# A change to a kernel

A Trainium2 kernel in Tile. Each change is traced through the code before it is run; then its result is given, and at the end why.

## The inputs

From the reference program:

~~~python
D_MODEL = 1024
BATCH = 1
SEQ = 256
DEPTH = 2
N_MIXERS = 2
N_A_LAYERS = (DEPTH + 1) // 2
N_B_LAYERS = DEPTH // 2
GLA_HEADS = 4
GLA_DK = (D_MODEL // 2) // GLA_HEADS
GLA_DV = D_MODEL // GLA_HEADS
GLA_GATE_RANK = 16
GLA_GATE_NORM = 16.0
GLA_CHUNK = 64
GLA_QK = GLA_HEADS * GLA_DK
GLA_V = GLA_HEADS * GLA_DV
GLA_IN = 2 * GLA_QK + 2 * GLA_V + 2 * GLA_GATE_RANK
DIFF_HEADS = 8
DIFF_DH = D_MODEL // DIFF_HEADS // 2
DIFF_QK = DIFF_HEADS * 2 * DIFF_DH
DIFF_V = DIFF_HEADS * 2 * DIFF_DH
DIFF_IN = 2 * DIFF_QK + DIFF_V
Q_BLOCK = 128
REL_BUCKETS = 32
REL_MAX_DIST = 128
D_FF = 2816
EPS = 1e-6
kernel_name = "hybrid_gla_diffattn_macaron_encoder"
_drawn_inputs = setup_inputs
def setup_inputs(seed: int = 0) -> dict:
    key = jax.random.key(seed)
    ks = jax.random.split(key, 16)
    f32 = jnp.float32
    nrm = lambda k, shape, s: jax.random.normal(k, shape, f32) * s
    return {
        "x": nrm(ks[0], (BATCH, SEQ, D_MODEL), 1.0),
        "norm_g": 1.0 + nrm(ks[1], (DEPTH, 3, D_MODEL), 0.02),
        "ffn_w_gu": nrm(ks[2], (DEPTH, 2, D_MODEL, 2 * D_FF), D_MODEL ** -0.5),
        "ffn_w_down": nrm(ks[3], (DEPTH, 2, D_FF, D_MODEL), D_FF ** -0.5),
        "gla_w_in": nrm(ks[4], (N_A_LAYERS, D_MODEL, GLA_IN), D_MODEL ** -0.5),
        "gla_w_gate2": nrm(ks[5], (N_A_LAYERS, 2, GLA_GATE_RANK, GLA_QK), GLA_GATE_RANK ** -0.5),
        "gla_b_gate": nrm(ks[6], (N_A_LAYERS, 2, GLA_QK), 0.1),
        "gla_o_norm_g": 1.0 + nrm(ks[7], (N_A_LAYERS, GLA_DV), 0.02),
        "gla_w_out": nrm(ks[8], (N_A_LAYERS, GLA_V, D_MODEL), GLA_V ** -0.5),
        "diff_w_in": nrm(ks[9], (N_B_LAYERS, D_MODEL, DIFF_IN), D_MODEL ** -0.5),
        "diff_qk_norm_g": 1.0 + nrm(ks[10], (N_B_LAYERS, 2, DIFF_DH), 0.02),
        "diff_lambda": nrm(ks[11], (N_B_LAYERS, 4, DIFF_DH), 0.1),
        "diff_subln_g": 1.0 + nrm(ks[12], (N_B_LAYERS, 2 * DIFF_DH), 0.02),
        "diff_w_out": nrm(ks[13], (N_B_LAYERS, DIFF_V, D_MODEL), DIFF_V ** -0.5),
        "rel_bias_table": nrm(ks[14], (REL_BUCKETS, DIFF_HEADS), 0.5),
    }
def setup_inputs(seed=0):
    import zlib
    import numpy as np
    out = dict(_drawn_inputs(seed))
    spreads = {}
    factors = {'gla_o_norm_g': 4.221, 'diff_qk_norm_g': 4.228, 'diff_subln_g': 6.63}
    for name, (base, spread) in spreads.items():
        noise = np.random.default_rng([zlib.crc32(name.encode()), seed]).standard_normal(out[name].shape)
        drawn = base * np.exp(spread * noise) if base else spread * noise
        out[name] = __import__('jax').numpy.asarray(drawn.astype(out[name].dtype))
    for name, factor in factors.items():
        out[name] = (out[name] * factor).astype(out[name].dtype)
    return out
~~~

## The kernel

This version passes the check below.

~~~python
import math
from contextlib import ExitStack
import numpy as np
import concourse.bass as bass
import concourse.tile as tile
from concourse import mybir
from concourse._compat import with_exitstack
F32 = mybir.dt.float32
FR = mybir.dt.float32r
I32 = mybir.dt.int32
AF = mybir.ActivationFunctionType
ALU = mybir.AluOpType
AX = mybir.AxisListType
P = 128
T = 256
D = 1024
KD = D // P
FF = 2816
NFB = FF // P
EPS = 1e-6
GH, DK, DV = 4, 128, 256
DH = 8
LAM_INIT = 0.8 - 0.6 * math.exp(-0.3)
LEVELS = (64, 32, 16, 8, 4, 2, 1)
CW = 256
N_STAGE = 3
N_W = 4
LOOK_DMA = 5
LOOK_SPLIT = 2
def weight_plan(w):
    plan = []
    def cols(a, start, width=CW):
        plan.append((a[:, start : start + width], KD, width))
    def ffn(i, j):
        gu, down = w["ffn_w_gu"][i, j], w["ffn_w_down"][i, j]
        for c in range(FF // CW):
            cols(gu, c * CW)
            cols(gu, FF + c * CW)
        for dc in range(D // CW):
            for k0 in range(0, NFB, KD):
                n = min(KD, NFB - k0)
                plan.append((down[k0 * P : (k0 + n) * P, dc * CW : (dc + 1) * CW], n, CW))
    ffn(0, 0)
    gla = w["gla_w_in"][0]
    cols(gla, gla.shape[1] - P, P)
    for c in (0, 2, 1, 3, 4, 5, 6, 7, 8, 9, 10, 11):
        cols(gla, c * CW)
    for c in range(4):
        cols(w["gla_w_out"][0], c * CW)
    ffn(0, 1)
    ffn(1, 0)
    for c in (0, 4, 1, 5, 2, 6, 3, 7, 8, 9, 10, 11):
        cols(w["diff_w_in"][0], c * CW)
    for c in range(4):
        cols(w["diff_w_out"][0], c * CW)
    ffn(1, 1)
    return plan
@with_exitstack
def trunk(ctx: ExitStack, tc: tile.TileContext, ins, out):
    nc = tc.nc
    mm = nc.tensor.matmul
    const = ctx.enter_context(tc.tile_pool(name="const", bufs=1))
    stage = ctx.enter_context(tc.tile_pool(name="stage", bufs=N_STAGE))
    wpool = ctx.enter_context(tc.tile_pool(name="wpool", bufs=N_W))
    xpool = ctx.enter_context(tc.tile_pool(name="xpool", bufs=1))
    ev = ctx.enter_context(tc.tile_pool(name="ev", bufs=2))
    small = ctx.enter_context(tc.tile_pool(name="small", bufs=2))
    psA = ctx.enter_context(tc.tile_pool(name="psA", bufs=6, space=bass.MemoryType.PSUM))
    psB = ctx.enter_context(tc.tile_pool(name="psB", bufs=2, space=bass.MemoryType.PSUM))
    dram = ctx.enter_context(tc.tile_pool(name="dram", bufs=1, space=bass.MemoryType.DRAM))
    plan = weight_plan(ins)
    staged, split = {}, {}
    state = {"dma": 0, "split": 0, "use": 0}
    def prefetch(n):
        while state["dma"] < min(len(plan), n + LOOK_DMA + 1):
            i = state["dma"]
            src, nk, width = plan[i]
            t = stage.tile([P, KD, CW], F32, tag="stage", name=f"stage{i}")
            nc.sync.dma_start(t[:, :nk, :width], src.rearrange("(k p) n -> p k n", p=P))
            staged[i] = t
            state["dma"] += 1
    def split_weights(n):
        while state["split"] < min(len(plan), n + LOOK_SPLIT + 1):
            i = state["split"]
            _, nk, width = plan[i]
            t = staged.pop(i)
            w = wpool.tile([P, KD, 2, CW], FR, tag="w", name=f"w{i}")
            step = 2 if i < 2 else 4
            for k0 in range(0, nk, step):
                ks = slice(k0, min(k0 + step, nk))
                nc.scalar.activation(w[:, ks, 0, :width], t[:, ks, :width], AF.Copy)
                nc.vector.tensor_tensor(
                    out=w[:, ks, 1, :width], in0=t[:, ks, :width],
                    in1=w[:, ks, 0, :width].bitcast(F32), op=ALU.subtract,
                )
            split[i] = w
            state["split"] += 1
    def next_weights():
        n = state["use"]
        state["use"] += 1
        prefetch(n)
        split_weights(n)
        return split.pop(n)
    def mm1(ps, w, ms, act, k, first, last):
        mm(ps, lhsT=w[:, k, 0, ms], rhs=act[:, k, 0, :], start=first, stop=False)
        mm(ps, lhsT=w[:, k, 0, ms], rhs=act[:, k, 1, :], start=False, stop=False)
        mm(ps, lhsT=w[:, k, 1, ms], rhs=act[:, k, 0, :], start=False, stop=last)
    def project1(w, act, name):
        ps = psA.tile([P, 2, T], F32, tag="A", name=name)
        for b in range(2):
            for k in range(KD):
                mm1(ps[:, b, :], w, slice(b * P, (b + 1) * P), act, k, k == 0, k == KD - 1)
        return ps
    def mm3(ps, w, ms, act, k, first, last, wk=None):
        wk = k if wk is None else wk
        mm(ps, lhsT=w[:, wk, 0, ms], rhs=act[:, k, :, :], start=first, stop=False)
        mm(ps[:, 0:T], lhsT=w[:, wk, 1, ms], rhs=act[:, k, 0, :], start=False, stop=last)
    def project(w, act, name):
        banks = []
        for b in range(2):
            ps = psA.tile([P, 512], F32, tag="A", name=f"{name}_{b}")
            for k in range(KD):
                mm3(ps, w, slice(b * P, (b + 1) * P), act, k, k == 0, k == KD - 1)
            banks.append(ps)
        return banks
    def project_tok(w, act, name):
        ps = psA.tile([P, 2, CW], F32, tag="A", name=name)
        for t in range(2):
            ts_ = slice(t * P, (t + 1) * P)
            for k in range(KD):
                mm(ps[:, t, :], lhsT=act[:, k, 0, ts_], rhs=w[:, k, 0, :], start=k == 0, stop=False)
                mm(ps[:, t, :], lhsT=act[:, k, 0, ts_], rhs=w[:, k, 1, :], start=False, stop=False)
                mm(ps[:, t, :], lhsT=act[:, k, 1, ts_], rhs=w[:, k, 0, :], start=False, stop=k == KD - 1)
        return ps
    def join(banks, out_t):
        h = ev.tile([P, 2, T], F32, tag="half", name="half")
        for b, ps in enumerate(banks):
            nc.scalar.copy(h[:, b, :], ps[:, T:512])
            nc.vector.tensor_tensor(out=out_t[:, b, :], in0=ps[:, 0:T], in1=h[:, b, :], op=ALU.add)
    def rsqrt(v, shape, name):
        y = small.tile(shape, F32, tag=f"rs_y{shape[1]}", name=f"{name}_y")
        t = small.tile(shape, F32, tag=f"rs_t{shape[1]}", name=f"{name}_t")
        nc.vector.tensor_scalar(out=t.bitcast(I32), in0=v.bitcast(I32), scalar1=1, scalar2=None, op0=ALU.logical_shift_right)
        nc.vector.tensor_scalar(out=y.bitcast(I32), in0=t.bitcast(I32), scalar1=-1.0, scalar2=float(0x5F3759DF), op0=ALU.mult, op1=ALU.add)
        for _ in range(3):
            nc.vector.scalar_tensor_tensor(out=t, in0=y, scalar=-0.5, in1=y, op0=ALU.mult, op1=ALU.mult)
            nc.vector.tensor_tensor(out=t, in0=t, in1=v, op=ALU.mult)
            nc.vector.scalar_tensor_tensor(out=y, in0=t, scalar=1.5, in1=y, op0=ALU.add, op1=ALU.mult)
        return y
    cst = const.tile([P, 2 * P + 8], F32, name="cst")
    warm = const.tile([P, 1], F32, name="warm")
    nc.vector.memset(warm, 0.0)
    nc.scalar.activation(warm, warm, AF.Silu)
    nc.scalar.dma_start(cst, ins["c_mats"])
    ident = cst[:, 0:P]
    tri = cst[:, P : 2 * P]
    inv_d, inv_dv, inv_dh2, sel64 = (cst[:, 2 * P + a : 2 * P + b] for a, b in ((0, 1), (1, 2), (2, 3), (4, 6)))
    NG = 48
    rows = const.tile([NG, P], F32, name="rows")
    nc.scalar.dma_start(rows, ins["norm_g"].rearrange("l s (k p) -> (l s k) p", p=P))
    par = const.tile([P, NG], F32, name="par")
    par2 = const.tile([P, 5], F32, name="par2")
    def load_params():
        rows2 = const.tile([5, P], F32, name="rows2")
        nc.sync.dma_start(rows2[0:2, :], ins["gla_o_norm_g"].rearrange("o (k p) -> (o k) p", p=P))
        nc.sync.dma_start(rows2[2:3, :], ins["diff_subln_g"])
        for i in range(2):
            for j in range(2):
                nc.sync.dma_start(rows2[3 + i : 4 + i, j * 64 : (j + 1) * 64], ins["diff_qk_norm_g"][0, i : i + 1, :])
        pst = psB.tile([P, 512], F32, tag="B", name="ps_rows2")
        nc.tensor.transpose(out=pst[:, 0:5], in_=rows2, identity=ident[0:5, 0:5])
        nc.scalar.copy(par2, pst[:, 0:5])
    x = xpool.tile([P, KD, T], F32, tag="x", name="x")
    class Norm:
        def __init__(self, idx):
            self.idx = idx
            self.x2 = xpool.tile([P, KD, 2, T], FR, tag="x2", name=f"x2_{idx}")
            self.acc = ev.tile([P, T], F32, tag="acc", name=f"acc{idx}")
        def block(self, d):
            self.split(d, x[:, d, :])
            self.square(d)
        def split(self, d, src):
            g = par[:, self.idx * KD + d : self.idx * KD + d + 1]
            nc.scalar.activation(self.x2[:, d, 0, :], src, AF.Copy, scale=g)
            nc.vector.scalar_tensor_tensor(
                out=self.x2[:, d, 1, :], in0=src, scalar=g,
                in1=self.x2[:, d, 0, :].bitcast(F32), op0=ALU.mult, op1=ALU.subtract,
            )
        def square(self, d):
            if d == 0:
                nc.scalar.activation(self.acc, x[:, d, :], AF.Square)
            else:
                sq = ev.tile([P, T], F32, tag="sq", name="sq")
                nc.scalar.activation(sq, x[:, d, :], AF.Square)
                nc.vector.tensor_tensor(out=self.acc, in0=self.acc, in1=sq, op=ALU.add)
        def finish(self):
            self.stats()
            self.spread()
        def stats(self):
            ps = psB.tile([P, 512], F32, tag="B", name=f"ps_ms{self.idx}")
            for t in range(2):
                mm(ps[:, t : t + 1], lhsT=self.acc[:, t * P : (t + 1) * P], rhs=inv_d, start=True, stop=True)
            self.var = small.tile([P, 2], F32, tag="var", name=f"var{self.idx}")
            nc.vector.tensor_scalar(out=self.var, in0=ps[:, 0:2], scalar1=EPS, scalar2=None, op0=ALU.add)
            self.r = rsqrt(self.var, [P, 2], f"r{self.idx}")
        def spread(self):
            ps = psB.tile([P, 512], F32, tag="B", name=f"ps_r{self.idx}")
            for t in range(2):
                mm(ps[:, t * P : (t + 1) * P], lhsT=self.r[:, t : t + 1].broadcast_to([P, P]), rhs=ident, start=True, stop=True)
            self.rb = ev.tile([P, 1, T], F32, tag="rb", name=f"rb{self.idx}")
            nc.scalar.copy(self.rb, ps[:, None, 0:T])
            self.rb2 = self.rb.broadcast_to([P, 2, T])
    def down(act, nk, coef, norm):
        for dc in range(D // CW):
            banks = [psA.tile([P, 512], F32, tag="A", name=f"ps_d{dc}_{b}") for b in range(2)]
            for k0 in range(0, nk, KD):
                w = next_weights()
                n = min(KD, nk - k0)
                for b in range(2):
                    for k in range(n):
                        mm3(banks[b], w, slice(b * P, (b + 1) * P), act, k0 + k, k0 + k == 0, k0 + k == nk - 1, wk=k)
            finish_block(banks, dc, coef, norm)
    def finish_block(banks, dc, coef, norm):
        for b, ps in enumerate(banks):
            d = 2 * dc + b
            for h in range(ps.shape[1] // T):
                nc.vector.scalar_tensor_tensor(
                    out=x[:, d, :], in0=ps[:, h * T : (h + 1) * T], scalar=coef,
                    in1=x[:, d, :], op0=ALU.mult, op1=ALU.add,
                )
            if norm is not None:
                norm.block(d)
        if norm is None:
            store(dc)
    def out_proj(act, norm, parts, late):
        held = []
        for dc in range(2):
            banks = [psA.tile([P, T], F32, tag="A", name=f"ps_w{dc}_{b}") for b in range(2)]
            held.append((banks, next_weights()))
        def slices(banks, w, ks):
            for b in range(2):
                for k in ks:
                    mm1(banks[b], w, slice(b * P, (b + 1) * P), act, k, k == 0, k == KD - 1)
        for n, ks in enumerate(parts):
            for dc in range(2):
                slices(*held[dc], ks)
                if n == len(parts) - 1:
                    finish_block(held[dc][0], dc, 1.0, norm)
            if n < len(late):
                late[n]()
        for dc in range(2, 4):
            ps = psA.tile([P, 2, T], F32, tag="A", name=f"ps_w{dc}")
            banks = [ps[:, b, :] for b in range(2)]
            slices(banks, next_weights(), range(KD))
            finish_block(banks, dc, 1.0, norm)
    def store(dc):
        ps = psB.tile([P, 512], F32, tag="B", name=f"ps_o{dc}")
        for t in range(2):
            for b in range(2):
                nc.tensor.transpose(
                    out=ps[:, t * T + b * P : t * T + (b + 1) * P],
                    in_=x[:, 2 * dc + b, t * P : (t + 1) * P], identity=ident,
                )
        o = ev.tile([P, 2, T], F32, tag="half", name="o_tm")
        nc.scalar.copy(o, ps.rearrange("p (t c) -> p t c", t=2))
        nc.sync.dma_start(out[0].rearrange("(t p) c -> p t c", p=P)[:, :, dc * CW : (dc + 1) * CW], o)
    def first_norm():
        n = Norm(0)
        with ExitStack() as xctx:
            xp = xctx.enter_context(tc.tile_pool(name="xin", bufs=1))
            x_tm = xp.tile([P, 2, D], F32, name="x_tm")
            for t in range(2):
                nc.sync.dma_start(x_tm[:, t, :], ins["x"][0, t * P : (t + 1) * P, :])
            prefetch(0)
            pst = psB.tile([P, 512], F32, tag="B", name="ps_rows")
            nc.tensor.transpose(out=pst[:, 0:NG], in_=rows, identity=ident[0:NG, 0:NG])
            nc.scalar.copy(par, pst[:, 0:NG])
            tiles = []
            for kp in range(KD // 2):
                tiles.append(psA.tile([P, 512], F32, tag="A", name=f"ps_x{kp}"))
            for t in range(2):
                for k in range(KD):
                    nc.tensor.transpose(
                        out=tiles[k // 2][:, (k % 2) * T + t * P : (k % 2) * T + (t + 1) * P],
                        in_=x_tm[:, t, k * P : (k + 1) * P], identity=ident,
                    )
            for k in range(KD):
                n.split(k, tiles[k // 2][:, (k % 2) * T : (k % 2 + 1) * T])
            split_weights(0 - LOOK_SPLIT)
            for kp in range(KD // 2):
                nc.vector.tensor_copy(x[:, 2 * kp : 2 * kp + 2, :], tiles[kp].rearrange("p (k t) -> p k t", k=2))
            for k in range(KD):
                n.square(k)
        return n
    def ffn(norm, nxt, first=False):
        with ExitStack() as fctx:
            fp = fctx.enter_context(tc.tile_pool(name="ffn", bufs=2))
            a2 = fp.tile([P, NFB, 2, T], FR, tag="a2", name="a2", bufs=1)
            for c in range(FF // CW):
                if first and c == 3:
                    load_params()
                    relative_bias()
                pg = project(next_weights(), norm.x2, f"ps_g{c}")
                if c == 0:
                    norm.finish()
                gate = fp.tile([P, 2, T], F32, tag="gate", name="gate")
                join(pg, gate)
                nc.vector.tensor_tensor(out=gate, in0=gate, in1=norm.rb2, op=ALU.mult)
                sg = fp.tile([P, 2, T], F32, tag="sg", name="sg")
                nc.scalar.activation(sg, gate, AF.Silu)
                nc.vector.tensor_tensor(out=sg, in0=sg, in1=norm.rb2, op=ALU.mult)
                pu = project(next_weights(), norm.x2, f"ps_u{c}")
                up = fp.tile([P, 2, T], F32, tag="up", name="up")
                join(pu, up)
                nc.vector.tensor_tensor(out=up, in0=up, in1=sg, op=ALU.mult)
                cs = slice(2 * c, 2 * c + 2)
                nc.scalar.activation(a2[:, cs, 0, :], up, AF.Copy)
                nc.vector.tensor_tensor(out=a2[:, cs, 1, :], in0=up, in1=a2[:, cs, 0, :].bitcast(F32), op=ALU.subtract)
            n2 = Norm(nxt) if nxt is not None else None
            down(a2, NFB, 0.5, n2)
        return n2
    def gla(norm, nxt):
        QK = KD // 2
        with ExitStack() as gctx:
            gp = gctx.enter_context(tc.tile_pool(name="gla", bufs=1))
            w2g = gp.tile([P, 2, GH * DK], F32, name="w2g")
            nc.gpsimd.memset(w2g[64:128], 0.0)
            for d in range(2):
                nc.sync.dma_start(w2g[96 + 16 * d : 112 + 16 * d, d, :], ins["gla_w_gate2"][0, d])
                nc.sync.dma_start(w2g[64:65, d, :], ins["gla_b_gate"][0, d : d + 1, :])
            masks = gp.tile([P, len(LEVELS), P], I32, name="masks")
            nc.sync.dma_start(masks, ins["c_masks"])
            qk = gp.tile([P, 2, 8, P], F32, name="qk")
            sd = gp.tile([P, 2, GH, P], F32, name="sd")
            sx = gp.tile([P, 2, GH, P], F32, name="sx")
            v_tm = gp.tile([P, 2, GH * DV], F32, name="v_tm")
            g_tm = gp.tile([P, 2, GH * DV], F32, name="g_tm")
            with tc.tile_pool(name="glb", bufs=2) as lp:
                lr = lp.tile([P, T], F32, tag="lr", name="lr", bufs=1)
                w = next_weights()
                ps = psB.tile([P, 512], F32, tag="B", name="ps_lr")
                for k in range(KD):
                    mm1(ps[:, 0:T], w, slice(0, P), norm.x2, k, k == 0, k == KD - 1)
                norm.stats()
                def qk_block(i):
                    is_k, hp = i % 2, i // 2
                    pq = project1(next_weights(), norm.x2, f"ps_qk{i}")
                    if i == 0:
                        norm.spread()
                    dst = qk[:, is_k, 4 * hp : 4 * hp + 4, :].rearrange("p (h t) c -> p h (t c)", t=2)
                    if is_k:
                        nc.vector.tensor_tensor(out=dst, in0=pq, in1=norm.rb2, op=ALU.mult)
                    else:
                        nc.vector.scalar_tensor_tensor(out=dst, in0=pq, scalar=DK ** -0.5, in1=norm.rb2, op0=ALU.mult, op1=ALU.mult)
                def v_block(c):
                    pv = project_tok(next_weights(), norm.x2, f"ps_v{c}")
                    for t in range(2):
                        nc.scalar.activation(v_tm[:, t, c * CW : (c + 1) * CW], pv[:, t, :], AF.Copy, scale=norm.r[:, t : t + 1])
                def g_block(c):
                    pg = project_tok(next_weights(), norm.x2, f"ps_gg{c}")
                    for t in range(2):
                        nc.scalar.activation(g_tm[:, t, c * CW : (c + 1) * CW], pg[:, t, :], AF.Copy, scale=norm.r[:, t : t + 1])
                qk_block(0)
                nc.gpsimd.memset(lr[64:96], 1.0)
                nc.vector.tensor_tensor(out=lr[96:128], in0=ps[96:128, 0:T], in1=norm.rb[96:128, 0, :], op=ALU.mult)
                qk_block(1)
                pre = [lp.tile([P, 8, P + 1], F32, tag="pre", name=f"pre{d}") for d in range(2)]
                la = lp.tile([P, 4, 512], F32, tag="la", name="la", bufs=1)
                z = []
                for j in range(4):
                    t, d = divmod(j, 2)
                    ps = psA.tile([P, 512], F32, tag="A", name=f"ps_z{t}_{d}")
                    mm(ps, lhsT=lr[64:128, t * P : (t + 1) * P], rhs=w2g[64:128, d, :], start=True, stop=True)
                    z.append(ps)
                    nc.scalar.activation(la[:, j, :], ps, AF.Abs)
                nc.scalar.activation(la, la, AF.Exp, scale=-1.0)
                nc.scalar.activation(la, la, AF.Ln, bias=1.0)
                for j in range(4):
                    nc.vector.scalar_tensor_tensor(out=la[:, j, :], in0=z[j], scalar=0.0, in1=la[:, j, :], op0=ALU.min, op1=ALU.subtract)
                qk_block(2)
                qk_block(3)
                for gh in range(2):
                    for d in range(2):
                        if gh == 0:
                            nc.gpsimd.memset(pre[d][:, :, 0:1], 0.0)
                        ps = psA.tile([P, 4, P], F32, tag="A", name=f"ps_p{d}_{gh}")
                        for g in range(4):
                            hh = 2 * gh + g // 2
                            mm(ps[:, g, :], lhsT=la[:, 2 * (g % 2) + d, hh * P : (hh + 1) * P], rhs=tri, start=True, stop=True)
                        nc.scalar.copy(pre[d][:, 4 * gh : 4 * gh + 4, 1 : P + 1], ps)
                def scores(pairs, name, cross=False):
                    banks = []
                    for t in range(2):
                        ps = psA.tile([P, GH, P], F32, tag="A", name=f"{name}_{t}")
                        for hh in range(GH):
                            (q, k), b = pairs[hh // 2], hh % 2
                            mm(ps[:, hh, :], lhsT=k[:, 2 * b + t, :],
                               rhs=q[:, 2 * b + (1 - t if cross else t), :], start=True, stop=True)
                        banks.append(ps)
                    return banks
                def decayed(level, hp):
                    gs = slice(4 * hp, 4 * hp + 4)
                    pf, pb = pre[0][:, gs], pre[1][:, gs]
                    a = lp.tile([P, 2, 4, P], F32, tag="arg", name=f"arg{level}_{hp}")
                    if level == P:
                        av = a.rearrange("p q (h t) c -> p q h t c", t=2)
                        f4, b4 = (z.rearrange("p (h t) c -> p h t c", t=2) for z in (pf, pb))
                        bm = b4[:, :, 0, P : P + 1].broadcast_to([P, 2, P])
                        fm = f4[:, :, 0, P : P + 1].broadcast_to([P, 2, P])
                        nc.vector.tensor_tensor(out=av[:, 0, :, 0, :], in0=bm, in1=b4[:, :, 0, 0:P], op=ALU.subtract)
                        nc.vector.tensor_tensor(out=av[:, 1, :, 0, :], in0=fm, in1=f4[:, :, 0, 1 : P + 1], op=ALU.subtract)
                        nc.scalar.activation(av[:, :, :, 0, :], av[:, :, :, 0, :], AF.Exp)
                        nc.scalar.activation(av[:, 0, :, 1, :], f4[:, :, 1, 1 : P + 1], AF.Exp)
                        nc.scalar.activation(av[:, 1, :, 1, :], b4[:, :, 1, 0:P], AF.Exp)
                    else:
                        s, n = level, P // (2 * level)
                        def v4(z):
                            return z.rearrange("p g (n w) -> p g n w", w=2 * s)
                        f0, f1, b0 = v4(pf[:, :, 0:P]), v4(pf[:, :, 1 : P + 1]), v4(pb[:, :, 0:P])
                        fm = f0[:, :, :, s : s + 1].broadcast_to([P, 4, n, s])
                        bm = b0[:, :, :, s : s + 1].broadcast_to([P, 4, n, s])
                        aq, ak = v4(a[:, 0]), v4(a[:, 1])
                        lo, hi = slice(0, s), slice(s, 2 * s)
                        subs = [(aq[:, :, :, hi], f1[:, :, :, hi], fm), (aq[:, :, :, lo], bm, b0[:, :, :, lo])]
                        if s > 1:
                            subs += [(ak[:, :, :, lo], fm, f1[:, :, :, lo]), (ak[:, :, :, hi], b0[:, :, :, hi], bm)]
                        for o, i0, i1 in subs:
                            nc.vector.tensor_tensor(out=o, in0=i0, in1=i1, op=ALU.subtract)
                        n = 1 if s == 1 else 2
                        nc.scalar.activation(a[:, 0:n], a[:, 0:n], AF.Exp)
                    m = lp.tile([P, 2, 4, P], F32, tag="qkd", name=f"qkd{level}_{hp}")
                    if level == 1:
                        nc.vector.tensor_tensor(out=m[:, 0], in0=a[:, 0], in1=qk[:, 0, gs], op=ALU.mult)
                        return m[:, 0], qk[:, 1, gs]
                    nc.vector.tensor_tensor(out=m, in0=a, in1=qk[:, :, gs], op=ALU.mult)
                    return m[:, 0], m[:, 1]
                fill = [lambda c=c: v_block(c) for c in range(4)] + [lambda c=c: g_block(c) for c in range(4)]
                ps = scores([(qk[:, 0, gs], qk[:, 1, gs]) for gs in (slice(0, 4), slice(4, 8))], "ps_s0")
                for t in range(2):
                    nc.scalar.copy(sd[:, t], ps[t])
                for li, s in enumerate(LEVELS):
                    ms = [decayed(s, hp) for hp in range(2)]
                    if len(fill) > 1:
                        fill.pop(0)()
                    ps = scores(ms, f"ps_s{s}")
                    for t in range(2):
                        nc.vector.copy_predicated(sd[:, t], masks[:, li : li + 1, :].broadcast_to([P, GH, P]), ps[t])
                ps = scores([decayed(P, hp) for hp in range(2)], "ps_sx", cross=True)
                for t in range(2):
                    nc.scalar.copy(sx[:, t], ps[t])
                g_last = fill.pop(0)
                assert not fill
            with tc.tile_pool(name="glc", bufs=2) as op_:
                o2 = op_.tile([P, KD, 2, T], FR, name="o2", bufs=1)
                o = op_.tile([P, GH, 2, T], F32, name="o", bufs=1)
                held, tot = {}, {}
                def attend(hp):
                    tot[hp] = small.tile([P, 4], F32, tag="otot", name="otot")
                    for b in range(2):
                        hh = 2 * hp + b
                        ps = held[hh] = psA.tile([P, 2, DV], F32, tag="A", name=f"ps_av{hh}")
                        vs = slice(hh * DV, (hh + 1) * DV)
                        for it in range(2):
                            mm(ps[:, it, :], lhsT=sd[:, it, hh, :], rhs=v_tm[:, it, vs], start=True, stop=False)
                            mm(ps[:, it, :], lhsT=sx[:, 1 - it, hh, :], rhs=v_tm[:, 1 - it, vs], start=False, stop=True)
                        for it in range(2):
                            sq = op_.tile([P, DV], F32, tag="osq", name="osq")
                            nc.scalar.activation(sq, ps[:, it, :], AF.Square, accum_out=tot[hp][:, 2 * b + it : 2 * b + it + 1])
                def gate(hp):
                    gs = g_tm[:, :, 2 * hp * DV : 2 * (hp + 1) * DV]
                    nc.scalar.activation(gs, gs, AF.Silu)
                def normalize(hp):
                    var = small.tile([P, 4], F32, tag="ovar", name="ovar")
                    nc.vector.tensor_scalar(out=var, in0=tot[hp], scalar1=1.0 / DV, scalar2=EPS, op0=ALU.mult, op1=ALU.add)
                    ro = rsqrt(var, [P, 4], "ro")
                    for b in range(2):
                        hh = 2 * hp + b
                        for t in range(2):
                            nc.vector.scalar_tensor_tensor(
                                out=o[:, hh, t, :], in0=held[hh][:, t, :], scalar=ro[:, 2 * b + t : 2 * b + t + 1],
                                in1=g_tm[:, t, hh * DV : (hh + 1) * DV], op0=ALU.mult, op1=ALU.mult,
                            )
                        ps = psB.tile([P, 2, T], F32, tag="B", name=f"ps_oT{hh}")
                        for v in range(2):
                            for t in range(2):
                                nc.tensor.transpose(out=ps[:, v, t * P : (t + 1) * P], in_=o[:, hh, t, v * P : (v + 1) * P], identity=ident)
                        for v in range(2):
                            og = par2[:, v : v + 1]
                            nc.scalar.activation(o2[:, 2 * hh + v, 0, :], ps[:, v, :], AF.Copy, scale=og)
                            nc.vector.scalar_tensor_tensor(
                                out=o2[:, 2 * hh + v, 1, :], in0=ps[:, v, :], scalar=og,
                                in1=o2[:, 2 * hh + v, 0, :].bitcast(F32), op0=ALU.mult, op1=ALU.subtract,
                            )
                gate(0)
                attend(0)
                g_last()
                normalize(0)
                gate(1)
                attend(1)
                n2 = Norm(nxt)
                out_proj(o2, n2, [range(0, 4), range(4, 8)], [lambda: normalize(1)])
        return n2
    frel_d = dram.tile([DH, 2 * T - 1], F32, name="frel_d")
    def relative_bias():
        with tc.tile_pool(name="rel", bufs=1) as rp:
            tab = rp.tile([32, DH], F32, name="tab")
            nc.scalar.dma_start(tab, ins["rel_bias_table"])
            oh = rp.tile([32, 512], F32, name="oh")
            nc.scalar.dma_start(oh, ins["c_buckets"])
            ps = psB.tile([P, 512], F32, tag="B", name="ps_rel")
            mm(ps[0:DH, :], lhsT=tab, rhs=oh, start=True, stop=True)
            f = rp.tile([DH, 512], F32, name="f")
            nc.scalar.copy(f, ps[0:DH, :])
            nc.scalar.dma_start(frel_d, f[:, 0 : 2 * T - 1])
    def diff(norm, nxt):
        with ExitStack() as octx:
            dp = octx.enter_context(tc.tile_pool(name="dif", bufs=1))
            lamv = dp.tile([P, 4, 64], F32, name="lamv")
            nc.sync.dma_start(lamv, ins["diff_lambda"][0].rearrange("a b -> (a b)").partition_broadcast(P))
            lp_ = small.tile([P, 2, 64], F32, tag="lamp", name="lamp", bufs=1)
            lam4 = lamv.rearrange("p (a b) d -> p a b d", b=2)
            nc.vector.tensor_tensor(out=lp_, in0=lam4[:, :, 0, :], in1=lam4[:, :, 1, :], op=ALU.mult)
            le = small.tile([P, 2], F32, tag="lame", name="lame", bufs=1)
            nc.vector.tensor_reduce(out=le, in_=lp_, axis=AX.X, op=ALU.add)
            nc.scalar.activation(le, le, AF.Exp)
            nlam = small.tile([P, 1], F32, tag="nlam", name="nlam", bufs=1)
            nc.vector.tensor_tensor(out=nlam, in0=le[:, 1:2], in1=le[:, 0:1], op=ALU.subtract)
            nc.vector.tensor_scalar(out=nlam, in0=nlam, scalar1=-LAM_INIT, scalar2=None, op0=ALU.add)
            gqk = small.tile([P, 1], F32, tag="gqk", name="gqk", bufs=1)
            nc.vector.scalar_tensor_tensor(out=gqk, in0=par2[:, 3:4], scalar=0.125, in1=par2[:, 4:5], op0=ALU.mult, op1=ALU.mult)
            gsub = small.tile([P, 1], F32, tag="gsub", name="gsub", bufs=1)
            nc.vector.tensor_scalar(out=gsub, in0=par2[:, 2:3], scalar1=1.0 - LAM_INIT, scalar2=None, op0=ALU.mult)
            evx = small.tile([P, 2], F32, tag="evx", name="evx", bufs=1)
            o2 = dp.tile([P, KD, 2, T], FR, name="do2")
            d2 = octx.enter_context(tc.tile_pool(name="dif2", bufs=2))
            raw, tot, qkx, qkn, bias, sc, v_tm, dT = {}, {}, {}, {}, {}, {}, {}, {}
            def qk_block(hp, i):
                pq = raw[hp, i] = project_tok(next_weights(), norm.x2, f"ps_dqk{hp}_{i}")
                if hp == 0 and i == 0:
                    norm.stats()
                    nc.vector.tensor_scalar(out=evx, in0=norm.var, scalar1=EPS, scalar2=None, op0=ALU.mult)
                if i == 0:
                    tot[hp] = small.tile([P, 2, 2, 4], F32, tag="dtot", name=f"dtot{hp}")
                sq = d2.tile([P, 2, CW], F32, tag="dsq", name="dsq", bufs=3)
                nc.scalar.activation(sq, pq, AF.Square)
                nc.vector.tensor_reduce(out=tot[hp][:, i], in_=sq.rearrange("p t (g d) -> p t g d", d=64), axis=AX.X, op=ALU.add)
            def qk_stats(hp):
                bias[hp] = d2.tile([P, 2, 2, T], F32, tag="bias", name=f"bias{hp}")
                for qt in range(2):
                    src = bass.AP(frel_d.tensor, frel_d.offset + 2 * hp * (2 * T - 1) + P * qt, [[1, P], [2 * T - 1, 2], [1, T]])
                    nc.sync.dma_start(bias[hp][:, qt], src)
                for t in range(2):
                    nc.vector.tensor_scalar(out=tot[hp][:, :, t, :], in0=tot[hp][:, :, t, :], scalar1=1.0 / 64, scalar2=evx[:, t : t + 1], op0=ALU.mult, op1=ALU.add)
                r = rsqrt(tot[hp].rearrange("p i t g -> p (i t g)"), [P, 16], "dr").rearrange("p (i t g) -> p i t g", i=2, t=2)
                qkx[hp] = d2.tile([P, 2, 2, CW], F32, tag="qkx", name=f"qkx{hp}")
                for i in range(2):
                    v4 = [z.rearrange("p t (g d) -> p t g d", d=64) for z in (qkx[hp][:, i], raw.pop((hp, i)))]
                    nc.vector.tensor_tensor(out=v4[0], in0=v4[1], in1=r[:, i, :, :, None].broadcast_to([P, 2, 4, 64]), op=ALU.mult)
            def qk_norm(hp):
                qkn[hp] = d2.tile([P, 2, 2, T], F32, tag="qkn", name=f"qkn{hp}")
                for i in range(2):
                    ps = psB.tile([P, 2, T], F32, tag="B", name=f"ps_f{hp}_{i}")
                    for b in range(2):
                        for t in range(2):
                            nc.tensor.transpose(out=ps[:, b, t * P : (t + 1) * P], in_=qkx[hp][:, i, t, b * P : (b + 1) * P], identity=ident)
                    if i == 0:
                        nc.scalar.copy(qkn[hp][:, 0, :, ::-1], ps)
                    else:
                        nc.scalar.activation(qkn[hp][:, 1], ps, AF.Copy, scale=gqk)
            def softmax(hp, b):
                hd = 2 * hp + b
                ps = [psA.tile([P, 512], F32, tag="A", name=f"ps_sc{hd}_{c}") for c in range(2)]
                for qt in range(2):
                    for c in range(2):
                        rs = slice(64 * c, 64 * c + 64)
                        mm(ps[c][:, qt * T : (qt + 1) * T], lhsT=qkn[hp][rs, 0, b, qt * P : (qt + 1) * P], rhs=qkn[hp][rs, 1, b, :], start=True, stop=True)
                s = sc[hd] = d2.tile([P, 2, 2, T], F32, tag="s", name=f"s{hd}")
                mx = small.tile([P, 4], F32, tag="mx", name="mx")
                sm = small.tile([P, 4], F32, tag="sm", name="sm")
                for c in range(2):
                    for qt in range(2):
                        nc.vector.tensor_tensor_reduce(
                            out=s[:, c, qt, :], in0=ps[c][:, qt * T : (qt + 1) * T], in1=bias[hp][:, qt, b, :], scale=1.0,
                            scalar=-3.0e38, op0=ALU.add, op1=ALU.max, accum_out=mx[:, 2 * c + qt : 2 * c + qt + 1],
                        )
                nc.vector.tensor_scalar(out=mx, in0=mx, scalar1=-1.0, scalar2=None, op0=ALU.mult)
                for c in range(2):
                    for qt in range(2):
                        j = 2 * c + qt
                        nc.scalar.activation(s[:, c, qt, :], s[:, c, qt, :], AF.Exp, bias=mx[:, j : j + 1], accum_out=sm[:, j : j + 1])
                nc.vector.reciprocal(out=sm, in_=sm)
                nc.vector.tensor_scalar(out=sm[:, 2:4], in0=sm[:, 2:4], scalar1=nlam, scalar2=None, op0=ALU.mult)
                for qt in range(2):
                    nc.vector.tensor_scalar(out=s[:, 0, qt, :], in0=s[:, 0, qt, :], scalar1=sm[:, qt : qt + 1], scalar2=None, op0=ALU.mult)
                    nc.vector.scalar_tensor_tensor(out=s[:, 0, qt, :], in0=s[:, 1, qt, :], scalar=sm[:, 2 + qt : 3 + qt], in1=s[:, 0, qt, :], op0=ALU.mult, op1=ALU.add)
            def flip(hp):
                dT[hp] = d2.tile([P, 2, 2, T], F32, tag="dT", name=f"dT{hp}", bufs=3)
                for b in range(2):
                    hd = 2 * hp + b
                    s = sc.pop(hd)
                    pT = psB.tile([P, 512], F32, tag="B", name=f"ps_T{hd}")
                    for kt in range(2):
                        for qt in range(2):
                            nc.tensor.transpose(out=pT[:, kt * T + qt * P : kt * T + (qt + 1) * P], in_=s[:, 0, qt, kt * P : (kt + 1) * P], identity=ident)
                    nc.scalar.copy(dT[hp][:, b], pT.rearrange("p (k q) -> p k q", k=2))
            def v_block(c):
                pv = project_tok(next_weights(), norm.x2, f"ps_dv{c}")
                v_tm[c] = d2.tile([P, 2, CW], F32, tag="v", name="dv_tm")
                for t in range(2):
                    nc.scalar.activation(v_tm[c][:, t, :], pv[:, t, :], AF.Copy, scale=norm.r[:, t : t + 1])
            def attend(c):
                po = psA.tile([P, 2, 2, P], F32, tag="A", name=f"ps_do{c}")
                dtot = small.tile([P, 4], F32, tag="dotot", name="dotot")
                for b in range(2):
                    for qt in range(2):
                        for kt in range(2):
                            mm(po[:, b, qt, :], lhsT=dT[c][:, b, kt, qt * P : (qt + 1) * P], rhs=v_tm[c][:, kt, b * P : (b + 1) * P], start=kt == 0, stop=kt == 1)
                for b in range(2):
                    for qt in range(2):
                        sq = d2.tile([P, P], F32, tag="dosq", name="dosq")
                        nc.scalar.activation(sq, po[:, b, qt, :], AF.Square, accum_out=dtot[:, 2 * b + qt : 2 * b + qt + 1])
                nc.vector.tensor_scalar(out=dtot, in0=dtot, scalar1=1.0 / P, scalar2=EPS, op0=ALU.mult, op1=ALU.add)
                ro = rsqrt(dtot, [P, 4], "dro")
                o = d2.tile([P, 4, P], F32, tag="dsq", name="do", bufs=3)
                nc.vector.tensor_tensor(out=o, in0=po.rearrange("p b q d -> p (b q) d"), in1=ro[:, :, None].broadcast_to([P, 4, P]), op=ALU.mult)
                ps = psB.tile([P, 2, T], F32, tag="B", name=f"ps_doT{c}")
                for b in range(2):
                    for qt in range(2):
                        nc.tensor.transpose(out=ps[:, b, qt * P : (qt + 1) * P], in_=o[:, 2 * b + qt, :], identity=ident)
                hs = slice(2 * c, 2 * c + 2)
                nc.scalar.activation(o2[:, hs, 0, ::-1], ps, AF.Copy, scale=gsub)
                nc.vector.scalar_tensor_tensor(
                    out=o2[:, hs, 1, ::-1], in0=ps, scalar=gsub, in1=o2[:, hs, 0, ::-1].bitcast(F32),
                    op0=ALU.mult, op1=ALU.subtract,
                )
            qk_block(0, 0)
            qk_block(0, 1)
            qk_block(1, 0)
            qk_stats(0)
            for hp in range(4):
                if hp < 3:
                    qk_block(hp + 1, 1)
                else:
                    v_block(1)
                qk_norm(hp)
                if hp > 0:
                    flip(hp - 1)
                softmax(hp, 0)
                if hp < 2:
                    qk_block(hp + 2, 0)
                elif hp == 2:
                    v_block(0)
                else:
                    attend(0)
                    v_block(2)
                softmax(hp, 1)
                if hp < 3:
                    qk_stats(hp + 1)
            attend(1)
            v_block(3)
            flip(3)
            attend(2)
            n2 = Norm(nxt)
            out_proj(o2, n2, [range(0, 4), range(4, 6), range(6, 8)], [lambda: attend(3)])
        return n2
    norm = first_norm()
    norm = ffn(norm, 1, first=True)
    norm = gla(norm, 2)
    norm = ffn(norm, 3)
    norm = ffn(norm, 4)
    norm = diff(norm, 5)
    ffn(norm, None)
def constants():
    i = np.arange(P)
    mats = np.zeros((P, 2 * P + 8), np.float32)
    mats[:, 0:P] = np.eye(P)
    mats[:, P : 2 * P] = (i[:, None] <= i[None, :]) / 16.0
    mats[:, 2 * P + 0] = 1.0 / D
    mats[:, 2 * P + 1] = 1.0 / DV
    mats[:, 2 * P + 2] = 1.0 / P
    mats[:64, 2 * P + 4] = 1.0 / 64
    mats[64:, 2 * P + 5] = 1.0 / 64
    xor = i[:, None] ^ i[None, :]
    masks = np.stack([(xor >= s) & (xor < 2 * s) for s in LEVELS], 1).astype(np.int32)
    rel = np.arange(-(T - 1), T)
    n = np.abs(rel)
    nf = np.maximum(n, 1).astype(np.float32)
    large = 8 + (np.log(nf / np.float32(8)) / np.float32(math.log(16)) * np.float32(8)).astype(np.int32)
    bucket = (rel > 0) * 16 + np.where(n < 8, n, np.minimum(large, 15))
    onehot = np.zeros((32, 512), np.float32)
    onehot[bucket, np.arange(2 * T - 1)] = 1.0
    return {"c_mats": mats, "c_masks": masks, "c_buckets": onehot}
_INS = [
    "x", "norm_g", "ffn_w_gu", "ffn_w_down", "gla_w_in", "gla_w_gate2", "gla_b_gate", "gla_o_norm_g",
    "gla_w_out", "diff_w_in", "diff_qk_norm_g", "diff_lambda", "diff_subln_g", "diff_w_out", "rel_bias_table",
]
def kernel(**inputs):
    import concourse.bacc as bacc
    from concourse.bass_utils import run_bass_kernel_spmd
    nc = bacc.Bacc("TRN2", target_bir_lowering=False, num_devices=1)
    host = {n: np.ascontiguousarray(inputs[n]) for n in _INS}
    host.update(constants())
    arrays, aps = {}, {}
    for name, a in host.items():
        arrays[f"in_{name}_dram"] = a
        aps[name] = nc.dram_tensor(f"in_{name}_dram", a.shape, mybir.dt.from_np(a.dtype), kind="ExternalInput").ap()
    out = nc.dram_tensor("out_0_dram", (1, T, D), F32, kind="ExternalOutput").ap()
    with tile.TileContext(nc) as tc:
        trunk(tc, aps, out)
    r = run_bass_kernel_spmd(nc, [arrays], core_ids=[0])
    return r.results[0]["out_0_dram"]
~~~

## The check

Each version is built for the chip and then run in the instruction-level simulator with its race detector on. The run must end, and the outputs must be finite and agree with the reference within bounds. A version can fail by a data race, a semaphore race, a deadlock, NaN or inf, wrong values, a read of memory that it has not written, or a refusal by the build. The simulator fills memory that was never written with NaN and refuses most reads of bytes that still belong to an earlier tile. Tile gives a tile its slot at its first write; tiles of one tag take their slots in the order in which the code first writes them, while other ready work may be reordered; a deadlock over slots is found when the kernel is built. The race detector takes semaphore waits and drains, with what follows from them, as order. Queue order serves between TensorE's matmuls and transposes, except in the row-tile case below; on another engine it does not order a compute instruction's write after an earlier compute instruction's read, whatever the distance. It also counts as data races, when nothing orders them, two engines on one PSUM bank and 32-partition quadrant, reads included; two matmuls from different row tiles of one tiling mode into one bank and quadrant; and two Pool instructions in which different Q7 cores both read or both write the same 16 partitions, the cores being counted from each operand's start partition. A wait on an engine's compute instruction covers its earlier compute instructions. Most reads of SBUF or PSUM bytes last written under another tensor's name are refused, padding included.

## Change 1, to the kernel above

~~~diff
--- before.py
+++ after.py
@@ -24,9 +24,9 @@
 LEVELS = (64, 32, 16, 8, 4, 2, 1)
 CW = 256
 N_STAGE = 3
-N_W = 4
+N_W = 5
 LOOK_DMA = 5
-LOOK_SPLIT = 2
+LOOK_SPLIT = 3
 def weight_plan(w):
     plan = []
     def cols(a, start, width=CW):
@@ -105,9 +105,11 @@
         mm(ps, lhsT=w[:, k, 0, ms], rhs=act[:, k, 0, :], start=first, stop=False)
         mm(ps, lhsT=w[:, k, 0, ms], rhs=act[:, k, 1, :], start=False, stop=False)
         mm(ps, lhsT=w[:, k, 1, ms], rhs=act[:, k, 0, :], start=False, stop=last)
-    def project1(w, act, name):
+    def project1(w, act, name, between=None):
         ps = psA.tile([P, 2, T], F32, tag="A", name=name)
         for b in range(2):
+            if b and between is not None:
+                between()
             for k in range(KD):
                 mm1(ps[:, b, :], w, slice(b * P, (b + 1) * P), act, k, k == 0, k == KD - 1)
         return ps
@@ -323,7 +325,7 @@
         QK = KD // 2
         with ExitStack() as gctx:
             gp = gctx.enter_context(tc.tile_pool(name="gla", bufs=1))
-            w2g = gp.tile([P, 2, GH * DK], F32, name="w2g")
+            w2g = gp.tile([P, 2, GH * DK], F32, tag="w2x", name="w2g")
             nc.gpsimd.memset(w2g[64:128], 0.0)
             for d in range(2):
                 nc.sync.dma_start(w2g[96 + 16 * d : 112 + 16 * d, d, :], ins["gla_w_gate2"][0, d])
@@ -332,9 +334,8 @@
             nc.sync.dma_start(masks, ins["c_masks"])
             qk = gp.tile([P, 2, 8, P], F32, name="qk")
             sd = gp.tile([P, 2, GH, P], F32, name="sd")
-            sx = gp.tile([P, 2, GH, P], F32, name="sx")
             v_tm = gp.tile([P, 2, GH * DV], F32, name="v_tm")
-            g_tm = gp.tile([P, 2, GH * DV], F32, name="g_tm")
+            la = gp.tile([P, 4, 512], F32, tag="g", name="la")
             with tc.tile_pool(name="glb", bufs=2) as lp:
                 lr = lp.tile([P, T], F32, tag="lr", name="lr", bufs=1)
                 w = next_weights()
@@ -342,9 +343,9 @@
                 for k in range(KD):
                     mm1(ps[:, 0:T], w, slice(0, P), norm.x2, k, k == 0, k == KD - 1)
                 norm.stats()
-                def qk_block(i):
+                def qk_block(i, between=None):
                     is_k, hp = i % 2, i // 2
-                    pq = project1(next_weights(), norm.x2, f"ps_qk{i}")
+                    pq = project1(next_weights(), norm.x2, f"ps_qk{i}", between)
                     if i == 0:
                         norm.spread()
                     dst = qk[:, is_k, 4 * hp : 4 * hp + 4, :].rearrange("p (h t) c -> p h (t c)", t=2)
@@ -363,19 +364,19 @@
                 qk_block(0)
                 nc.gpsimd.memset(lr[64:96], 1.0)
                 nc.vector.tensor_tensor(out=lr[96:128], in0=ps[96:128, 0:T], in1=norm.rb[96:128, 0, :], op=ALU.mult)
-                qk_block(1)
                 pre = [lp.tile([P, 8, P + 1], F32, tag="pre", name=f"pre{d}") for d in range(2)]
-                la = lp.tile([P, 4, 512], F32, tag="la", name="la", bufs=1)
                 z = []
+                def gate_logits():
+                    for j in range(4):
+                        t, d = divmod(j, 2)
+                        ps = psA.tile([P, 512], F32, tag="A", name=f"ps_z{t}_{d}")
+                        mm(ps, lhsT=lr[64:128, t * P : (t + 1) * P], rhs=w2g[64:128, d, :], start=True, stop=True)
+                        z.append(ps)
+                        nc.scalar.activation(la[:, j, :], ps, AF.Abs)
+                qk_block(1, gate_logits)
+                nc.scalar.activation(la, la, AF.Exp, scale=-1.0)
                 for j in range(4):
-                    t, d = divmod(j, 2)
-                    ps = psA.tile([P, 512], F32, tag="A", name=f"ps_z{t}_{d}")
-                    mm(ps, lhsT=lr[64:128, t * P : (t + 1) * P], rhs=w2g[64:128, d, :], start=True, stop=True)
-                    z.append(ps)
-                    nc.scalar.activation(la[:, j, :], ps, AF.Abs)
-                nc.scalar.activation(la, la, AF.Exp, scale=-1.0)
-                nc.scalar.activation(la, la, AF.Ln, bias=1.0)
-                for j in range(4):
+                    nc.scalar.activation(la[:, j, :], la[:, j, :], AF.Ln, bias=1.0)
                     nc.vector.scalar_tensor_tensor(out=la[:, j, :], in0=z[j], scalar=0.0, in1=la[:, j, :], op0=ALU.min, op1=ALU.subtract)
                 qk_block(2)
                 qk_block(3)
@@ -434,6 +435,7 @@
                         return m[:, 0], qk[:, 1, gs]
                     nc.vector.tensor_tensor(out=m, in0=a, in1=qk[:, :, gs], op=ALU.mult)
                     return m[:, 0], m[:, 1]
+                g_tm = gp.tile([P, 2, GH * DV], F32, tag="g", name="g_tm")
                 fill = [lambda c=c: v_block(c) for c in range(4)] + [lambda c=c: g_block(c) for c in range(4)]
                 ps = scores([(qk[:, 0, gs], qk[:, 1, gs]) for gs in (slice(0, 4), slice(4, 8))], "ps_s0")
                 for t in range(2):
@@ -447,7 +449,8 @@
                         nc.vector.copy_predicated(sd[:, t], masks[:, li : li + 1, :].broadcast_to([P, GH, P]), ps[t])
                 ps = scores([decayed(P, hp) for hp in range(2)], "ps_sx", cross=True)
                 for t in range(2):
-                    nc.scalar.copy(sx[:, t], ps[t])
+                    sx = gp.tile([P, 2, GH, P], F32, tag="w2x", name="sx")
+                nc.scalar.copy(sx[:, t], ps[t])
                 g_last = fill.pop(0)
                 assert not fill
             with tc.tile_pool(name="glc", bufs=2) as op_:
@@ -541,7 +544,7 @@
                     nc.vector.tensor_scalar(out=evx, in0=norm.var, scalar1=EPS, scalar2=None, op0=ALU.mult)
                 if i == 0:
                     tot[hp] = small.tile([P, 2, 2, 4], F32, tag="dtot", name=f"dtot{hp}")
-                sq = d2.tile([P, 2, CW], F32, tag="dsq", name="dsq", bufs=3)
+                sq = d2.tile([P, 2, CW], F32, tag="dsq", name="dsq")
                 nc.scalar.activation(sq, pq, AF.Square)
                 nc.vector.tensor_reduce(out=tot[hp][:, i], in_=sq.rearrange("p t (g d) -> p t g d", d=64), axis=AX.X, op=ALU.add)
             def qk_stats(hp):
@@ -594,7 +597,7 @@
                     nc.vector.tensor_scalar(out=s[:, 0, qt, :], in0=s[:, 0, qt, :], scalar1=sm[:, qt : qt + 1], scalar2=None, op0=ALU.mult)
                     nc.vector.scalar_tensor_tensor(out=s[:, 0, qt, :], in0=s[:, 1, qt, :], scalar=sm[:, 2 + qt : 3 + qt], in1=s[:, 0, qt, :], op0=ALU.mult, op1=ALU.add)
             def flip(hp):
-                dT[hp] = d2.tile([P, 2, 2, T], F32, tag="dT", name=f"dT{hp}", bufs=3)
+                dT[hp] = d2.tile([P, 2, 2, T], F32, tag="dT", name=f"dT{hp}")
                 for b in range(2):
                     hd = 2 * hp + b
                     s = sc.pop(hd)
@@ -617,11 +620,11 @@
                             mm(po[:, b, qt, :], lhsT=dT[c][:, b, kt, qt * P : (qt + 1) * P], rhs=v_tm[c][:, kt, b * P : (b + 1) * P], start=kt == 0, stop=kt == 1)
                 for b in range(2):
                     for qt in range(2):
-                        sq = d2.tile([P, P], F32, tag="dosq", name="dosq")
+                        sq = d2.tile([P, P], F32, tag="dosq", name="dosq", bufs=1)
                         nc.scalar.activation(sq, po[:, b, qt, :], AF.Square, accum_out=dtot[:, 2 * b + qt : 2 * b + qt + 1])
                 nc.vector.tensor_scalar(out=dtot, in0=dtot, scalar1=1.0 / P, scalar2=EPS, op0=ALU.mult, op1=ALU.add)
                 ro = rsqrt(dtot, [P, 4], "dro")
-                o = d2.tile([P, 4, P], F32, tag="dsq", name="do", bufs=3)
+                o = d2.tile([P, 4, P], F32, tag="dsq", name="do")
                 nc.vector.tensor_tensor(out=o, in0=po.rearrange("p b q d -> p (b q) d"), in1=ro[:, :, None].broadcast_to([P, 4, P]), op=ALU.mult)
                 ps = psB.tile([P, 2, T], F32, tag="B", name=f"ps_doT{c}")
                 for b in range(2):
@@ -643,6 +646,8 @@
                 else:
                     v_block(1)
                 qk_norm(hp)
+                if hp == 3:
+                    attend(0)
                 if hp > 0:
                     flip(hp - 1)
                 softmax(hp, 0)
@@ -651,7 +656,6 @@
                 elif hp == 2:
                     v_block(0)
                 else:
-                    attend(0)
                     v_block(2)
                 softmax(hp, 1)
                 if hp < 3:
~~~

### Trace

1. Hunks in order.
   - `N_W` 4→5 and `LOOK_SPLIT` 2→3: the slots of tag `w` and the number of weights split ahead.
   - `project1` gains `between`, called before the b=1 half.
   - `w2g` gets tag `w2x`. `sx` and `g_tm` leave the head of `gla`, and `la` moves to `gp` under tag `g`.
   - `qk_block` passes `between` on. The logits become `gate_logits`, called inside `qk_block(1)`, and Ln is done per j.
   - `g_tm` is created later under tag `g`.
   - `sx` is created inside `for t in range(2)` under tag `w2x`, and its copy now stands outside that loop.
   - In `diff`, `dsq` and `dT` drop to 2 bufs and `dosq` to 1, and `attend(0)` comes before `flip(2)`.

2. Weights. Can five `w` slots hold what is live? `next_weights` at n splits up to n+3, so n..n+3 is four tiles. `out_proj` holds two: n, and n+1 whose call splits up to n+4, which makes five. The third call, for dc=2, splits n+5. That tile takes the slot of w n, whose last matmuls `slices(*held[dc], ks)` were written before it. For staging, `prefetch(n)` reaches n+5 before the split of n+3, so n+3, n+4 and n+5 are unsplit: three tiles for three slots. In the first trip, `split_weights(0 - LOOK_SPLIT)` gives the bound -3+3+1=1, so only tile 0 is split, and `prefetch(0)` has already staged it. No cycle appears.

3. Space, per partition, with small tiles rounded to 32 B.
   - `wpool` is 5×16384=81920, `stage` 24576, `x` 8192, `x2` 16384 and `ev` 4096+3×2048=10240. Together these are 141312.
   - `const` is 1056+32+512+192+32+512=2336.
   - `small` comes to about 1696.
   - The base is therefore 145344.
   - `diff` adds `lamv` 1024, `do2` 16384, `dsq` 4096, `bias`, `qkx`, `qkn`, `s` and `dT` at 8192 each (40960), `dosq` 512 and `v` 4096: 67072.
   - The total is 212416, against about 208 KiB = 212992 in the Trainium skill's SBUF page. It fits by a few hundred bytes.
   - `gla` with `glb`: 4096+3584+8192+4096+8192+8192=36352, plus 1024+8256+8192+8192=25664, total 207360.
   - `gla` with `glc`: 36352+16384+8192+2048, total 208320.
   - `ffn`: 45056+12288 plus about 4128 for `rel`, total about 206816.
   - All fit, narrowly in `diff`.

4. `gate_logits` inside `qk_block(1)`. Is every operand ready? `lr[64:96]` is set by `nc.gpsimd.memset(lr[64:96], 1.0)` and `lr[96:128]` by the multiply, both written before the call. `w2g[64:128]` is filled by the memset and the DMAs. PSUM tag `A` holds `ps_qk1` and four z banks, five of six, and `ps_qk0` is freed by its own multiply. `ps_qk1`'s second half goes into its own bank, while Abs reads z banks, so no bank is shared between engines there. The accumulation groups of b=0 and b=1 share a bank, but b=0 has stopped before b=1 starts. The per-j Ln reads `la[:, j, :]` after the whole-tile Exp, and the min/subtract follows Ln on the same j. This closes.

5. Tag `g`. Does `g_tm` overwrite `la` early? `la`'s last readers are the `ps_p` matmuls, `lhsT=la[:, 2 * (g % 2) + d, ...]`, all written before `g_tm`'s first write in `g_block(0)`. That call is the fifth item of `fill`, popped at the fifth level. Over seven levels `fill` pops v0..v3 and g0..g2, leaving g3 as `g_last`. Its columns 768..1023 are written in `glc`, after `attend(0)` and before `gate(1)`. Every column has a writer before its read: `gate(0)` needs columns 0..511, from g0 and g1. The two tiles are 8192 bytes each, so the shared slot matches.

6. Tag `w2x`. Is the reuse in time harmless? `w2g` is last read by the four z matmuls, and `sx` is written after every level, so the slot wait can be met. Both tiles are 4096 bytes.

7. The `sx` lines themselves:
   `for t in range(2):` / `sx = gp.tile([P, 2, GH, P], F32, tag="w2x", name="sx")` / `nc.scalar.copy(sx[:, t], ps[t])`, the copy at the loop's outer indentation.
   Trip t=0 makes a tile that nothing writes, so it takes no slot. Trip t=1 makes a second tile and rebinds `sx` to it. After the loop t is 1, so the single copy is `sx[:, 1]` from `ps[1]`. `ps[0]`, the cross bank for t=0, is never read.
   Does another line write `sx[:, 0]`? The only remaining uses of the name are in `attend`, and they are reads.

8. The readers: `mm(ps[:, it, :], lhsT=sx[:, 1 - it, hh, :], rhs=v_tm[:, 1 - it, vs], start=False, stop=True)`.
   - it=0, hh=0 reads `sx[:, 1, 0]`, which was written.
   - it=1, hh=0 reads `sx[:, 0, 0]`, bytes 0..511 of the slot on all 128 partitions.
   Who wrote those bytes last? On partitions 64..127 it was `w2g`, through `nc.gpsimd.memset(w2g[64:128], 0.0)` and its DMAs, under another tensor's name. On partitions 0..63 `w2g` has no write at all, so they are unwritten or left by an earlier phase's tile in that space.
   Either way the simulator refuses the read under the stated check. It happens for every hh from 0 to 3, first in `attend(0)`, on every schedule. The earlier `sx` tile cannot supply the bytes: it was never written and is a different object.

9. Remaining places in `diff`. With `dT` at two slots, `flip(0)` runs at hp=1, `flip(1)` at hp=2, then `attend(0)` at hp=3 before `flip(2)`. So dT0 is consumed before dT2 is first written, and `attend(1)` precedes `flip(3)`. `attend(0)` needs `v_tm[0]`, made at hp=2. `v_block(2)` comes after `attend(0)`, so v's two slots turn over properly. `do` and `dsq` share two slots, and each use ends locally in transposes or a reduce. `dosq` at one slot only serialises the Square outputs, which nobody reads. Nothing here fails.

10. Weighing. No cycle over slots or unordered access was found, and the space sum closes below the limit, with a thin margin that leaves a build refusal as a lesser possibility. The certain fault is `sx[:, 0]`, read by the it=1 matmul in `attend(0)` although no line writes it. NaN or wrong values would need the simulator to let that read through, and its rule is to refuse. The forecast is a refused read of stale or unwritten memory.

Verdict before the run: it reads memory that it has not written, or goes out of bounds (chance of passing: 2 in 100).

### Result

The version read memory that it had not written, or went out of bounds.

~~~text
RuntimeError: Attempt to read data for sbuf tensor sx_2852 (id: 241) accessed memory that's potentially conflicting with
  - a2_190 (line 300, id: 29)
  - w2g_1864 (line 328, id: 171)
~~~

## Trying a fix

Steps 7 and 8 found this. `sx_2852` is the trip t=1 tile, whose `sx[:, 0]` nothing writes; `a2_190` (line 300) and `w2g_1864` (line 328) are the earlier owners of its bytes. One tile made before the loop, with the copy inside it, writes both halves.

~~~diff
--- before.py
+++ after.py
@@ -449,7 +449,7 @@
                         nc.vector.copy_predicated(sd[:, t], masks[:, li : li + 1, :].broadcast_to([P, GH, P]), ps[t])
                 ps = scores([decayed(P, hp) for hp in range(2)], "ps_sx", cross=True)
+                sx = gp.tile([P, 2, GH, P], F32, tag="w2x", name="sx")
                 for t in range(2):
-                    sx = gp.tile([P, 2, GH, P], F32, tag="w2x", name="sx")
-                nc.scalar.copy(sx[:, t], ps[t])
+                    nc.scalar.copy(sx[:, t], ps[t])
                 g_last = fill.pop(0)
                 assert not fill
~~~

Both halves of the single `sx` tile are written from `ps[0]` and `ps[1]` before `attend` reads them, and the `w2x` slot is free once the four z matmuls have read `w2g`. No space is added. The remaining risk is a fault in `diff` that the refusal hid. The order in `diff` closes on paper, with `attend(0)` before `flip(2)`, so a pass is likely. Chance of passing: 93 in 100.

The patched version passed the check.

The run confirms that writing both halves of one `sx` tile removes the refusal and that no second fault was hidden under this check; the patched version was not run on a chip. The patch cures the fault and gives up nothing of the change: the `w2x` sharing, the slot counts and the `between` call stay. The code shows no other copy left outside its loop. No hunk was tested alone.

## Why change 1 failed

The deciding rule comes from the check: most reads of bytes last written under another tensor's name are refused, as these matmuls' are, and sharing a slot writes nothing for the new tile. Before the change, the same matmuls were protected by `nc.scalar.copy(sx[:, t], ps[t])` inside its loop.

A chip would be harmed as well, by the code: the it = 1 output would add a product of foreign bytes and `v_tm` (not run).

The trace in hindsight. One count in step 2 is too general: three unsplit stage tiles hold from n = 1 on, but `prefetch(0)` writes the DMAs of tiles 0 to 5 before any split, so tiles 3 to 5 wait for slots that the splits of 0 to 2 free; no cycle follows, and the version was built. Steps 7 and 8 hold and decided it. Step 8 left the low partitions as "unwritten or left by an earlier phase's tile"; the message points to the second, an `a2` tile of an earlier `ffn`.

The recount agrees: 212416 bytes in `diff` against about 208 KiB, 208320 in `gla` with `glc`, five `w` tiles in `out_proj`, seven pops of `fill`. Step 10's doubt about a build refusal is settled, since the version reached the simulator. The patched version keeps the slot counts, the `between` call and the sharing of tags `g` and `w2x`, so together they pass the check.

To carry over. When a change moves a tile's allocation or its writes, run each loop variable to its last value and list which indices are written in the very tile that the name holds at the reads, against every index read there. Indenting the copy alone would not have been enough here: with the allocation still inside the loop, `sx[:, 0]` would be written in the trip t=0 tile, while `attend` reads the trip t=1 tile.
